# A change to a kernel

A Trainium2 kernel in Tile. Each change is traced through the code before it is run; then its result is given, and at the end why.

## The inputs

From the reference program:

~~~python
D_MODEL = 1024
BATCH = 1
SEQ = 512
DEPTH = 4
CHUNK = 64
QBLOCK = 128
ROPE_THETA = 10000.0
NORM_EPS = 1e-6
N_MIXERS = 3
A_HEADS = 8
A_QK_DIM = 64
A_V_DIM = 2 * A_QK_DIM
A_WIDTH = A_HEADS * A_V_DIM
A_QK_WIDTH = A_HEADS * 2 * A_QK_DIM
A_IN = 2 * A_QK_WIDTH + A_WIDTH + A_WIDTH
B_WIDTH = D_MODEL
B_CONV = 31
B_IN = 3 * B_WIDTH
C_HEADS = 8
C_NOPE = 128
C_ROPE = 64
C_QK = C_NOPE + C_ROPE
C_V = 128
C_Q_LORA = 256
C_KV_LORA = 128
C_WIDTH = C_HEADS * C_V
C_IN = C_Q_LORA + C_KV_LORA + C_ROPE + C_WIDTH
N_A = (DEPTH + 2) // 3
N_B = (DEPTH + 1) // 3
N_C = DEPTH // 3
DEPTH_2 = 2
GRID_W = 64
CTX_LEN = 256
N_EVEN = (DEPTH_2 + 1) // 2
N_ODD = DEPTH_2 // 2
EPS = 1e-6
CHUNK_2 = 128
D_A = D_MODEL
A_GROUPS = 8
A_GROUP_DIM = D_A // A_GROUPS
D_B = D_MODEL
HYENA_ORDER = 2
SHORT_CONV = 3
FILTER_EMB = 33
FILTER_BANDS = (FILTER_EMB - 1) // 2
FILTER_HIDDEN = 64
DECAY_TARGET = 1e-2
FAST_DECAY_PCT = 0.3
SLOW_DECAY_PCT = 1.5
HEAD_DIM = 128
N_HEADS = D_MODEL // HEAD_DIM
def setup_inputs(seed=0):
    out = dict(first_inputs(seed))
    for name, value in second_inputs(seed + 1).items():
        if name != "x":
            out[name + "_2"] = value
    return out
def setup_inputs(seed=0):
    import zlib
    import numpy as np
    out = dict(_drawn_inputs(seed))
    spreads = {}
    factors = {'b_b_in': 3.141,
     'b_conv_b': 2.937,
     'b_ln_b': 4.838,
     'c_norm_g': 4.516,
     'c_cq_norm_g': 7.579,
     'c_ckv_norm_g': 4.888,
     'c_q_norm_g': 6.356,
     'c_k_norm_g': 6.575,
     'gmlp_ln_g_2': 3.204,
     'gmlp_ln_b_2': 3.15,
     'gmlp_b_s_2': 193.39}
    for name, (base, spread) in spreads.items():
        noise = np.random.default_rng([zlib.crc32(name.encode()), seed]).standard_normal(out[name].shape)
        drawn = base * np.exp(spread * noise) if base else spread * noise
        out[name] = __import__('jax').numpy.asarray(drawn.astype(out[name].dtype))
    for name, factor in factors.items():
        out[name] = (out[name] * factor).astype(out[name].dtype)
    return out
~~~

## The kernel

This version passes the check below. Parts that the changes do not touch are left out, as marked.

~~~python
import math
from contextlib import ExitStack
from itertools import chain
import numpy as np
import concourse.bass as bass
import concourse.tile as tile
from concourse import mybir
from concourse.masks import make_identity
F32 = mybir.dt.float32
F32R = mybir.dt.float32r
BF16 = mybir.dt.bfloat16
AF = mybir.ActivationFunctionType
ALU = mybir.AluOpType
AX = mybir.AxisListType
PSUM = bass.MemoryType.PSUM
DRAM = bass.MemoryType.DRAM
P = 128
EPS = 1e-6
def f(ap):
    return ap.bitcast(F32)
class Ctx:
    pass
def setup(es, tc, A, index):
    k = Ctx()
    k.tc, k.nc, k.A, k.index = tc, tc.nc, A, index
    nc = tc.nc
    k.const = es.enter_context(tc.tile_pool(name="const", bufs=1))
    k.dram = es.enter_context(tc.tile_pool(name="dram", bufs=1, space=DRAM))
    k.psp = es.enter_context(tc.tile_pool(name="psp", bufs=1, space=PSUM))
    k.ident = k.const.tile([P, P], F32, name="ident")
    make_identity(nc, k.ident)
# ... lines 32 to 59 left out
def ps(k, tag, bufs=1, pool=None):
    return (pool or k.lps).tile([P, 512], F32, tag=tag, name=tag, bufs=bufs)
def mmps(k):
    return k.psp.tile([P, 512], F32, tag="mm", name="mm", bufs=2)
def tps(k):
    return k.psp.tile([P, 512], F32, tag="tp", name="tp", bufs=1)
def s2(k, w=512, dt=F32):
    return k.tmp.tile([P, w], dt, tag="s2", name="s2", bufs=k.s2_bufs)
def st(k, w=8, tag="st"):
    return k.st.tile([P, w], F32, tag=tag, name=tag, bufs=16)
# ... lines 70 to 72 left out
def split(k, H, L, src, act=True):
    nc = k.nc
    if act:
        nc.scalar.activation(out=H, in_=src, func=AF.Copy)
    else:
        nc.vector.tensor_copy(out=H, in_=src)
    nc.vector.tensor_tensor(out=L, in0=src, in1=f(H), op=ALU.subtract)
def wload(k, ap, n, nk, raws=None):
    nc = k.nc
    per = max(1, 1024 // n)
    out = []
    for k0 in range(0, nk, per):
        kk = min(per, nk - k0)
        if raws:
            raw = raws[k0 // per]
        else:
            raw = k.raw.tile([P, kk * n], F32, tag="raw", name="raw", bufs=k.raw_bufs)
            nc.sync.dma_start(out=raw, in_=ap[:, k0 * n:(k0 + kk) * n])
        H = k.wsp.tile([P, kk * n], F32R, tag="wh", name="wh", bufs=k.w_bufs)
        L = k.wsp.tile([P, kk * n], F32R, tag="wl", name="wl", bufs=k.w_bufs)
        split(k, H, L, raw)
        for t in range(kk):
            out.append((H[:, t * n:(t + 1) * n], L[:, t * n:(t + 1) * n]))
    return out
def together(k, calls):
    last = calls[0]()
    with k.tc.high_priority():
        for c in calls[1:]:
            i = c()
            k.tc.add_manual_dep(i.ins, last.ins.name, mybir.DependencyInfo(
                mybir.DependencyClass.NoSync, mybir.DependencyReason.DATA), reason="together")
            last = i
def cut(pair, a, n):
    return pair[0][:, a:a + n], pair[1][:, a:a + n]
def mm3(k, out, terms):
    n = len(terms)
    for i, ((sh, sl), (mh, ml)) in enumerate(terms):
        k.nc.tensor.matmul(out=out, lhsT=sh, rhs=mh, start=(i == 0), stop=False)
        k.nc.tensor.matmul(out=out, lhsT=sh, rhs=ml, start=False, stop=False)
        k.nc.tensor.matmul(out=out, lhsT=sl, rhs=mh, start=False, stop=(i == n - 1))
class Tr:
    def __init__(self, k, nk=8, n=512, pool=None, tag="T", bufs=None, per=4):
        self.pool, self.tag, self.bufs = pool or k.tpool, tag, bufs or k.t_bufs
        self.nk, self.n, self.per = nk, n, per
        self.p = [None] * (-(-nk // per))
    def piece(self, i):
        if self.p[i] is None:
            w = min(self.per, self.nk - self.per * i)
            self.p[i] = tuple(self.pool.tile([P, w, self.n], F32R, tag=self.tag, name=self.tag + c, bufs=self.bufs)
                              for c in "hl")
        return self.p[i]
    def at(self, kk, lo=0, n=None):
        h, l = self.piece(kk // self.per)
        n = self.n - lo if n is None else n
        return h[:, kk % self.per, lo:lo + n], l[:, kk % self.per, lo:lo + n]
def power(k, ss, w, mult, add, tag="st"):
    nc = k.nc
    a = st(k, w, tag)
    nc.vector.tensor_scalar(out=a, in0=ss, scalar1=mult, scalar2=add, op0=ALU.mult, op1=ALU.add)
    r = st(k, w, tag)
    nc.gpsimd.tensor_tensor(out=r, in0=a, in1=k.neghalf[:, 0:w], op=ALU.pow)
    return r
def row_rstd(k, xm, j):
    ss = st(k, 1)
    k.nc.scalar.activation(out=j, in_=xm, func=AF.Square, accum_out=ss)
    return power(k, ss, 1, 1.0 / 1024, EPS)
def norm_T(k, xm, g, T, m, b=None):
# ... lines 140 to 142 left out
    sl = slice(m * P, (m + 1) * P)
    for hf in range(2):
        hs = slice(512 * hf, 512 * hf + 512)
        if hf:
            nc.vector.tensor_scalar(out=xn[:, hs], in0=xm[:, hs], scalar1=r, scalar2=None, op0=ALU.mult)
        else:
            nc.scalar.activation(out=xn[:, hs], in_=xm[:, hs], func=AF.Copy, scale=r)
    for hf in range(2):
        t = k.nbank() if k.nbank else tps(k)
        for q in range(4):
            c = 4 * hf + q
            nc.tensor.transpose(out=t[:, q * P:(q + 1) * P], in_=xn[:, c * P:(c + 1) * P], identity=k.ident)
        H, L = T.piece(hf)
        t3 = t.rearrange("p (q t) -> p q t", q=4)
        if b is None:
            for q in range(4):
                c = 4 * hf + q
                nc.scalar.activation(out=H[:, q, sl], in_=t3[:, q], func=AF.Copy, scale=g[:, c:c + 1])
            for q in range(4):
                c = 4 * hf + q
                nc.vector.scalar_tensor_tensor(out=L[:, q, sl], in0=t3[:, q], scalar=g[:, c:c + 1], in1=f(H[:, q, sl]),
                                               op0=ALU.mult, op1=ALU.subtract)
        else:
            w3 = s2(k).rearrange("p (q t) -> p q t", q=4)
            for q in range(4):
                c = 4 * hf + q
                if hf:
                    nc.vector.tensor_scalar(out=w3[:, q], in0=t3[:, q], scalar1=g[:, c:c + 1], scalar2=b[:, c:c + 1],
                                            op0=ALU.mult, op1=ALU.add)
                else:
                    nc.scalar.activation(out=w3[:, q], in_=t3[:, q], func=AF.Identity, scale=g[:, c:c + 1],
                                         bias=b[:, c:c + 1])
            split(k, H[:, :, sl], L[:, :, sl], w3)
def tok_mm(k, T, m, w, off=0, ks=None):
    p = mmps(k)
    n = w[0][0].shape[-1]
    mm3(k, p[:, 0:n], [(T.at(off + i, m * P, P), w[i]) for i in range(len(w))])
    return p
def add_out(*a, **kw):
    for _ in add_out_steps(*a, **kw):
        pass
def add_out_steps(k, W, T, nk=8, x=None, nt=4, gate=None, after=None, order=None, off=0, lag=2):
# ... lines 185 to 187 left out
    for g in range(2):
        w = wload(k, W[g], 512, nk)
        for m in range(nt):
            if g == 0 and order:
                order(m)
            y = tok_mm(k, T, m, w, off)
# ... lines 194 to 196 left out
            else:
                t = s2(k)
# ... lines 199 to 202 left out
            yield
# ... lines 204 to 206 left out
def turns(*gens):
    gens = [(iter(g[0]), g[1]) if isinstance(g, tuple) else (iter(g), 1) for g in gens]
    while gens:
        for g in list(gens):
            for _ in range(g[1]):
                if g in gens and next(g[0], True):
                    gens.remove(g)
        yield
def run(*gens):
    for _ in turns(*gens):
        pass
class Late(list):
    def flush(self):
        now, self[:] = self[:], []
        for d in now:
            d()
def grp(w, cols):
    kk = w.shape[0] // 128
    return np.concatenate([w[:, a:b] for a, b in cols], 1).reshape(kk, 128, -1).transpose(1, 0, 2).reshape(128, -1)
def grps(w, groups):
    return np.ascontiguousarray(np.stack([grp(w, c) for c in groups]))
def col(v):
    return np.asarray(v).reshape(-1, 128).T
def rope_np(seq, dim):
    inv = (np.float32(1.0) / (np.float32(10000.0) ** (np.arange(0, dim, 2, dtype=np.float32) / np.float32(dim))))
    ang = np.arange(seq, dtype=np.float32)[:, None] * inv[None, :].astype(np.float32)
    return np.cos(ang.astype(np.float32)), np.sin(ang.astype(np.float32))
def prep(i):
    i = {n: np.asarray(v) for n, v in i.items()}
    A = {}
    vecs, index, off = ([], []), {}, [0, 0]
    def addvec(name, v, s=0):
        c = col(v)
        index[name] = (s, off[s], c.shape[1])
        vecs[s].append(c)
        off[s] += c.shape[1]
    A["x"] = np.ascontiguousarray(i["x"][0].reshape(4, 128, 1024))
# ... lines 244 to 252 stand in the diff
        addvec(f"a_sub_{j}", i["a_sub_norm_g"][j])
    A["a_qk_g"] = np.concatenate([i["a_q_norm_g"], i["a_k_norm_g"]], 1)
    A["a_lam"] = np.stack([i["a_lam_q1"], i["a_lam_k1"], i["a_lam_q2"], i["a_lam_k2"]], 1)
    c, s = rope_np(512, 64)
    A["rope"] = np.ascontiguousarray(np.stack([c, s]).reshape(2, 4, 128, 32).transpose(2, 0, 1, 3))
    A["b_in"] = grps(i["b_w_in"][0], [[(128 * c, 128 * c + 128), (1024 + 128 * c, 1152 + 128 * c)] for c in range(8)]
                     + [[(2048 + 256 * g, 2304 + 256 * g)] for g in range(4)])
    A["b_out"] = grps(i["b_w_out"][0], [[(0, 512)], [(512, 1024)]])
    for n in ("b_norm_g", "b_b_in", "b_conv_w", "b_conv_b", "b_ln_g", "b_ln_b", "c_norm_g"):
        addvec(n, i[n][0])
    wc = i["c_w_in"][0]
    A["c_in0"] = grps(wc, [[(0, 448)]])
    A["c_in1"] = grps(wc, [[(448 + 256 * g, 704 + 256 * g)] for g in range(4)])
    A["c_uq"] = grps(i["c_w_uq"][0], [[(384 * u, 384 * u + 128), (384 * u + 192, 384 * u + 320),
                                       (384 * u + 128, 384 * u + 192), (384 * u + 320, 384 * u + 384)]
# ... lines 268 to 281 left out
def second(i, A, addvec):
# ... lines 283 to 286 left out
    for l in range(2):
# ... lines 288 to 294 left out
        for p in range(6):
            A[f"f_dn_{l}_{p}"] = grps(dn[max(0, 512 * p - 256):512 * p + 256], [[(0, 512)], [(512, 1024)]])
# ... lines 297 to 334 left out
def hyena_consts(n, A):
# ... lines 336 to 345 left out
    kk = np.arange(n // 2)
    om = math.pi * (2 * kk + 1) / (2 * n)
    sg = np.where(kk % 2 == 0, 1.0, -1.0)
    mc = np.cos(np.outer(order, om))
    ms = -sg * np.sin(np.outer(order, om))
    for nm, m in (("c", mc), ("s", ms)):
        A[f"h_m{nm}_{n}"] = np.ascontiguousarray(m.reshape(n // 128, 128, n // 2).transpose(1, 0, 2).astype(f32))
    kf = np.concatenate([kk, n - 1 - kk])
    om = math.pi * (2 * kf + 1) / (2 * n)
    sg = np.where(kf % 2 == 0, 1.0, -1.0)
    th = np.outer(np.arange(n // 2) + 0.5, om)
    cp = np.cos(th) + sg * np.sin(th)
    cm = np.cos(th) - sg * np.sin(th)
# ... lines 359 to 362 left out
def sa(k, w=512, tag="sa"):
    return k.lay.tile([P, w], F32, tag=tag, name=tag, bufs=2)
def chunk_mask(k):
    mask = k.lay.tile([P, 512], F32, name="mask", bufs=1)
    k.nc.gpsimd.memset(mask, 0.0)
    k.nc.gpsimd.memset(mask[0:64, 448:512], -1e30)
    return mask
def softmax_exp(k, mask, e, s, scale, mn, sm):
    n = s.shape[-1]
    k.nc.vector.tensor_tensor_reduce(out=e, in0=s, in1=mask[:, 512 - n:512], scale=-scale, scalar=3e38, op0=ALU.add,
                                     op1=ALU.min, accum_out=mn)
    k.nc.scalar.activation(out=e, in_=e, func=AF.Exp, scale=-1.0, bias=mn, accum_out=sm)
def a_tables(k, j):
    nc, A = k.nc, k.A
    rows = s2(k)[:, 0:128]
    nc.sync.dma_start(out=rows, in_=A["a_qk_g"][j:j + 1, :].broadcast_to([P, 128]))
    C = k.lay.tile([P, 4, 2, 64], F32, tag="a_C", name="a_C", bufs=1)
    S = k.lay.tile([P, 4, 2, 64], F32, tag="a_S", name="a_S", bufs=1)
    rope = k.rope
    for t in range(2):
        for hf in range(2):
            cs = slice(32 * hf, 32 * hf + 32)
            ot = slice(32 - 32 * hf, 64 - 32 * hf)
            gown = rows[:, 64 * t + 32 * hf:64 * t + 32 * hf + 32].unsqueeze(1).to_broadcast([P, 4, 32])
            goth = rows[:, 64 * t + 32 - 32 * hf:64 * t + 64 - 32 * hf].unsqueeze(1).to_broadcast([P, 4, 32])
            nc.vector.tensor_tensor(out=C[:, :, t, cs], in0=rope[:, 0, :, :], in1=gown, op=ALU.mult)
            nc.vector.scalar_tensor_tensor(out=S[:, :, t, cs], in0=rope[:, 1, :, :], scalar=(-1.0 if hf == 0 else 1.0),
                                           in1=goth, op0=ALU.mult, op1=ALU.mult)
    return C, S
def a_lambda(k, j, lam_init):
    nc, A = k.nc, k.A
    r = s2(k)[:, 0:256].rearrange("p (a b) -> p a b", a=4)
    nc.sync.dma_start(out=r, in_=A["a_lam"][j:j + 1].broadcast_to([P, 4, 64]))
    pr = s2(k)[:, 0:128].rearrange("p (a b) -> p a b", a=2)
    s = k.lay.tile([P, 4], F32, tag="a_lams", name="a_lams", bufs=1)
    nc.vector.tensor_tensor(out=pr, in0=r[:, 0:3:2, :], in1=r[:, 1:4:2, :], op=ALU.mult)
    nc.vector.tensor_reduce(out=s[:, 0:2], in_=pr, axis=AX.X, op=ALU.add)
    nc.scalar.activation(out=s[:, 0:2], in_=s[:, 0:2], func=AF.Exp)
    nc.vector.scalar_tensor_tensor(out=s[:, 2:3], in0=s[:, 1:2], scalar=-lam_init, in1=s[:, 0:1],
                                   op0=ALU.add, op1=ALU.subtract)
    return s[:, 2:3]
def layer_a(k, j, lam_init, T, after, w0=None):
    nc, A = k.nc, k.A
    C, S = a_tables(k, j)
    nlam = a_lambda(k, j, lam_init)
    subg = k.lay.tile([P, 1], F32, tag="a_subg", name="a_subg", bufs=1)
    nc.vector.tensor_scalar(out=subg, in0=vec(k, f"a_sub_{j}"), scalar1=0.5 * (1.0 - lam_init), scalar2=None,
                            op0=ALU.mult)
# ... lines 411 to 527 stand in the diff
    nc, A = k.nc, k.A
    cw = k.lay.tile([P, 31, 8], F32, tag="b_cw", name="b_cw")
    nc.vector.tensor_scalar(out=cw, in0=vec(k, "b_conv_w").rearrange("p (t c) -> p t c", t=31), scalar1=0.5,
                            scalar2=None, op0=ALU.mult)
    hb = k.lay.tile([P, 24], F32, tag="b_hb", name="b_hb")
    nc.vector.tensor_scalar(out=hb, in0=vec(k, "b_b_in"), scalar1=0.5, scalar2=None, op0=ALU.mult)
    qb = k.lay.tile([P, 24], F32, tag="b_qb", name="b_qb")
    nc.vector.tensor_scalar(out=qb, in0=vec(k, "b_b_in"), scalar1=0.25, scalar2=None, op0=ALU.mult)
    hgb = k.lay.tile([P, 2, 8], F32, tag="b_hgb", name="b_hgb")
    nc.vector.tensor_scalar(out=hgb[:, 0], in0=vec(k, "b_ln_g"), scalar1=0.5, scalar2=None, op0=ALU.mult)
    nc.vector.tensor_scalar(out=hgb[:, 1], in0=vec(k, "b_ln_b"), scalar1=0.5, scalar2=None, op0=ALU.mult)
    bin_, cb, lg, lb = (vec(k, n) for n in ("b_b_in", "b_conv_b", "b_ln_g", "b_ln_b"))
    tok = [k.tpool.tile([P, 2, 1024], F32, tag="T", name="b_tok", bufs=k.t_bufs) for _ in range(2)]
    gate = [k.tpool.tile([P, 4, 512], F32, tag="T", name="b_gate", bufs=k.t_bufs) for _ in range(2)]
    def beside(n):
        for _ in range(n):
            next(side, None)
    def chan(w, off, pb=2):
        p = mmps(k)
        mm3(k, p, [(cut(w[kk], off, P), T.at(kk)) for kk in range(8)])
        return p
    def conv(cs, us):
        acc = [(ps(k, "b_c", 2), k.lay.tile([P, 512], F32, tag="b_p" + str(c % 2), name="b_p", bufs=1)) for c in cs]
        for t in range(31):
            for c, u, (av, ap) in zip(cs, us, acc):
# ... lines 553 to 559 left out
                else:
                    q = k.lay.tile([P, 512], F32, tag=f"b_m{c % 2}", name="b_m", bufs=4) if t else ap
                    nc.scalar.activation(out=q, in_=uk, func=AF.Copy, scale=w)
# ... lines 563 to 565 left out
        for c, (av, ap) in zip(cs, acc):
            o = k.lay.tile([P, 512], F32, tag="b_a" + str(c % 2), name="b_a", bufs=2)
            nc.vector.tensor_tensor(out=o, in0=av, in1=ap, op=ALU.add)
            sums.append(o)
        return cs, sums
    def turn(cs, accs):
        for c, acc in zip(cs, accs):
            t = ps(k, "bt", 2)
            for m in range(4):
                nc.tensor.transpose(out=t[:, m * P:(m + 1) * P], in_=acc[:, m * P:(m + 1) * P], identity=k.ident)
            for m2 in range(2):
                nc.scalar.activation(out=tok[m2][:, :, c * P:(c + 1) * P],
                                     in_=t[:, 256 * m2:256 * m2 + 256].rearrange("p (m q) -> p m q", m=2), func=AF.Copy)
    last = None
    ws = [wload(k, A["b_in"][c], 256, 8) for c in range(2)]
    for cu in range(4):
        us = []
        for c in (2 * cu, 2 * cu + 1):
            w = ws.pop(0)
            b = chan(w, P)
            th = s2(k)
            nc.scalar.activation(out=th, in_=b, func=AF.Tanh, scale=0.5, bias=hb[:, 8 + c:9 + c])
            a = chan(w, 0)
            ab = s2(k)
# ... lines 590 to 592 left out
            nc.vector.scalar_tensor_tensor(out=u[:, 30:542], in0=th, scalar=1.0, in1=ab, op0=ALU.add, op1=ALU.mult)
            us.append(u)
            ws.append(wload(k, A["b_in"][c + 2], 256, 8))
            beside(10)
            if c % 2 and last:
                turn(*last)
        last = conv((2 * cu, 2 * cu + 1), us)
    for g in range(4):
        w = ws.pop(0) if ws else wload(k, A["b_in"][8 + g], 256, 8)
        for c2 in range(2):
            c = 2 * g + c2
            p = chan(w, c2 * P)
            th = s2(k)
            nc.scalar.activation(out=th, in_=p, func=AF.Tanh, scale=0.5, bias=hb[:, 16 + c:17 + c])
            gb = s2(k)
            nc.scalar.activation(out=gb, in_=p, func=AF.Identity, scale=0.25, bias=qb[:, 16 + c:17 + c])
            nc.vector.scalar_tensor_tensor(out=gate[c // 4][:, c % 4], in0=th, scalar=1.0, in1=gb, op0=ALU.add, op1=ALU.mult)
            beside(2)
    turn(*last)
    for m in range(4):
        tm = tok[m // 2][:, m % 2]
        s6 = k.lay.tile([P, 2, 6], F32, tag="b_s6", name="b_s6", bufs=2)
        mv = st(k, 2)
# ... lines 616 to 618 left out
        r = power(k, mv[:, 1:2], 1, 1.0, EPS)
        nc.vector.tensor_scalar(out=tm, in0=tm, scalar1=mv[:, 0:1], scalar2=r, op0=ALU.subtract, op1=ALU.mult)
    for _ in side:
        pass
    O = Tr(k)
    for c in range(8):
        t = ps(k, "bt", 2)
        for m in range(4):
            nc.tensor.transpose(out=t[:, m * P:(m + 1) * P], in_=tok[m // 2][:, m % 2, c * P:(c + 1) * P],
                                identity=k.ident)
        th = s2(k)
        nc.scalar.activation(out=th, in_=t, func=AF.Tanh, scale=hgb[:, 0, c:c + 1], bias=hgb[:, 1, c:c + 1])
        z = s2(k)
        nc.scalar.activation(out=z, in_=t, func=AF.Identity, scale=lg[:, c:c + 1], bias=lb[:, c:c + 1])
        nc.vector.scalar_tensor_tensor(out=z, in0=th, scalar=1.0, in1=z, op0=ALU.add, op1=ALU.mult)
        nc.gpsimd.tensor_tensor(out=z, in0=z, in1=gate[c // 4][:, c % 4], op=ALU.mult)
        H, L = O.at(c)
        split(k, H, L, z)
    add_out(k, A["b_out"], O, after=after)
def layer_c(k, T, after):
    nc, A = k.nc, k.A
    sc = 192.0 ** -0.5
    rows = k.lay.tile([P, 2, 64], F32, tag="c_rows", name="c_rows")
    nc.sync.dma_start(out=rows, in_=A["c_rope_g"].broadcast_to([P, 2, 64]))
    C = k.lay.tile([P, 2, 4, 64], F32, tag="c_C", name="c_C")
    S = k.lay.tile([P, 2, 4, 64], F32, tag="c_S", name="c_S")
    for t in range(2):
        for hf in range(2):
            a, b = 32 * hf, 32 - 32 * hf
            nc.vector.tensor_tensor(out=C[:, t, :, a:a + 32], in0=k.rope[:, 0],
                                    in1=rows[:, t, a:a + 32].unsqueeze(1).to_broadcast([P, 4, 32]), op=ALU.mult)
            nc.vector.scalar_tensor_tensor(out=S[:, t, :, a:a + 32], in0=k.rope[:, 1],
                                           scalar=(-1.0 if hf == 0 else 1.0),
                                           in1=rows[:, t, b:b + 32].unsqueeze(1).to_broadcast([P, 4, 32]),
# ... lines 653 to 661 left out
    mask = chunk_mask(k)
    ga = [k.tpool.tile([P, 2, 1024], F32, tag="T", name="c_ga", bufs=k.t_bufs) for _ in range(2)]
    def rope(out, x, t, m, nh):
        for hf in range(2):
            a, b = 32 * hf, 32 - 32 * hf
            nc.vector.tensor_tensor(out=out[:, :, a:a + 32], in0=x[:, :, b:b + 32],
                                    in1=S[:, t, m, a:a + 32].unsqueeze(1).to_broadcast([P, nh, 32]), op=ALU.mult)
        t1 = k.lay.tile([P, nh, 64], F32, tag="c_t1", name="c_t1", bufs=2)
        nc.vector.tensor_tensor(out=t1, in0=x, in1=C[:, t, m].unsqueeze(1).to_broadcast([P, nh, 64]), op=ALU.mult)
        nc.vector.tensor_tensor(out=out, in0=out, in1=t1, op=ALU.add)
    lp = Late()
    def turn_c(m, cn, kr):
        t = tps(k)
        for q in range(3):
            nc.tensor.transpose(out=t[:, q * P:(q + 1) * P], in_=cn[:, q * P:(q + 1) * P], identity=k.ident)
        nc.tensor.transpose(out=t[:, 384:512], in_=kr.rearrange("p a b -> p (a b)"), identity=k.ident)
        sl = slice(m * P, (m + 1) * P)
        w3 = s2(k)[:, 0:384].rearrange("p (q t) -> p q t", q=3)
        nc.vector.tensor_tensor(out=w3, in0=t[:, 0:384].rearrange("p (q t) -> p q t", q=3),
                                in1=gl.unsqueeze(2).to_broadcast([P, 3, P]), op=ALU.mult)
        H, L = cT.piece(0)
        split(k, H[:, 0:3, sl], L[:, 0:3, sl], w3)
        split(k, H[:, 3, sl], L[:, 3, sl], t[:, 384:512])
    w = wload(k, A["c_in0"][0], 448, 8)
    for m in range(4):
        p = tok_mm(k, T, m, w)
        lp.flush()
        ss = st(k, 3)
        sq = s2(k)
        for i, (a, n) in enumerate(((0, 256), (256, 128), (384, 64))):
            nc.scalar.activation(out=sq[:, a:a + n], in_=p[:, a:a + n], func=AF.Square, scale=n ** -0.5,
                                 accum_out=ss[:, i:i + 1])
        r = power(k, ss, 3, 1.0, EPS)
        cn = s2(k)
        for i, (a, n) in enumerate(((0, 256), (256, 128), (384, 64))):
# ... lines 697 to 699 left out
        rope(kr[:, 0:1], cn[:, 384:448].unsqueeze(1), 1, m, 1)
        nc.vector.tensor_copy(out=kr[:, 1], in_=kr[:, 0])
        lp.append(lambda m=m, cn=cn, kr=kr: turn_c(m, cn, kr))
    lp.flush()
    O = Tr(k)
    units = {}
    def gates(g):
        w = wload(k, A["c_in1"][g], 256, 8)
        for m in range(4):
            p = tok_mm(k, T, m, w)
            th = s2(k, 256)
            nc.scalar.activation(out=th, in_=p[:, 0:256], func=AF.Tanh, scale=0.5)
            nc.vector.scalar_tensor_tensor(out=ga[m // 2][:, m % 2, 256 * g:256 * g + 256], in0=th, scalar=1.0,
                                           in1=p[:, 0:256], op0=ALU.add, op1=ALU.mult)
            yield
    def proj(u):
# ... lines 716 to 720 left out
        def turn_q(m, qn, qr):
            t = tps(k)
            for q in range(2):
                nc.tensor.transpose(out=t[:, q * P:(q + 1) * P], in_=qn[:, q * P:(q + 1) * P], identity=k.ident)
            for h in range(2):
                nc.tensor.transpose(out=t[:, (2 + h) * P:(3 + h) * P], in_=f(qr[:, h].rearrange("p a b -> p (a b)")),
                                    identity=k.ident)
            sl = slice(m * P, (m + 1) * P)
            nc.scalar.activation(out=qT[:, :, sl], in_=t[:, 0:256].rearrange("p (h t) -> p h t", h=2), func=AF.Copy,
                                 scale=qg)
            nc.scalar.activation(out=qrT[:, :, sl], in_=t[:, 256:512].rearrange("p (h t) -> p h t", h=2), func=AF.Copy)
        def turn_k(m, kn):
            t = tps(k)
            for h in range(2):
                nc.tensor.transpose(out=t[:, h * P:(h + 1) * P], in_=kn[:, h * P:(h + 1) * P], identity=k.ident)
            nc.scalar.activation(out=kT[:, :, m * P:(m + 1) * P], in_=t[:, 0:256].rearrange("p (h t) -> p h t", h=2), func=AF.Copy,
                                 scale=kg)
        w = wload(k, A["c_uq"][u], 384, 2)
        for m in range(4):
            p = tok_mm(k, cT, m, w)
            lp.flush()
            sq = s2(k)
            nc.scalar.activation(out=sq[:, 0:384], in_=p[:, 0:384], func=AF.Square)
            ss = st(k, 4)
            nc.vector.tensor_reduce(out=ss[:, 0:2], in_=sq[:, 0:256].rearrange("p (h d) -> p h d", h=2), axis=AX.X,
                                    op=ALU.add)
            nc.vector.tensor_reduce(out=ss[:, 2:4], in_=sq[:, 256:384].rearrange("p (h d) -> p h d", h=2), axis=AX.X,
                                    op=ALU.add)
            nc.vector.tensor_scalar(out=ss[:, 2:4], in0=ss[:, 2:4], scalar1=2.0, scalar2=None, op0=ALU.mult)
            r = power(k, ss, 4, 1.0 / 128, EPS)
            qn = s2(k)
            for h in range(2):
                nc.vector.tensor_scalar(out=qn[:, h * P:(h + 1) * P], in0=p[:, h * P:(h + 1) * P],
                                        scalar1=r[:, h:h + 1], scalar2=None, op0=ALU.mult)
            xr = k.lay.tile([P, 2, 64], F32, tag="c_xr", name="c_xr", bufs=2)
            nc.vector.tensor_tensor(out=xr, in0=p[:, 256:384].rearrange("p (h d) -> p h d", h=2),
                                    in1=r[:, 2:4].unsqueeze(2).to_broadcast([P, 2, 64]), op=ALU.mult)
            xo = qn[:, 256:384].rearrange("p (h d) -> p h d", h=2)
            rope(xo, xr, 0, m, 2)
            qr = k.lay.tile([P, 2, 2, 64], F32R, tag="c_qr", name="c_qr", bufs=2)
            split(k, qr[:, :, 0], qr[:, :, 1], xo)
            lp.append(lambda m=m, qn=qn, qr=qr: turn_q(m, qn, qr))
            yield
        w = wload(k, A["c_ukv"][u], 512, 1)
        for m in range(4):
            p = tok_mm(k, cT, m, w, off=2)
            lp.flush()
            sl = slice(m * P, (m + 1) * P)
            nc.scalar.activation(out=v[:, m, :], in_=p[:, 256:512], func=AF.Copy)
            ss = st(k, 2)
            sq = s2(k)
            for h in range(2):
                nc.scalar.activation(out=sq[:, h * P:(h + 1) * P], in_=p[:, h * P:(h + 1) * P], func=AF.Square,
                                     accum_out=ss[:, h:h + 1])
            r = power(k, ss, 2, 1.0 / 128, EPS)
            kn = s2(k)
# ... lines 777 to 779 left out
            lp.append(lambda m=m, kn=kn: turn_k(m, kn))
            yield
    late = Late()
    def attn(u, i):
        qT, qrT, kT, v = units[u]
        n = (i + 1) * P
        o = ps(k, "o")
        sm = st(k, 2, "sta")
        def mix(h, e):
            t = ps(k, "tq")
            for b in range(i + 1):
                nc.tensor.transpose(out=t[:, b * P:(b + 1) * P], in_=e[:, b * P:(b + 1) * P], identity=k.ident)
            wT = k.lay.tile([P, 512], F32, tag="c_wT", name="c_wT", bufs=2)
            nc.vector.tensor_copy(out=wT[:, 0:n], in_=t[:, 0:n])
            late.append(lambda: sum_up(h, wT))
        def sum_up(h, wT):
            for b in range(i + 1):
                nc.tensor.matmul(out=o[:, h * P:(h + 1) * P], lhsT=wT[:, b * P:(b + 1) * P],
# ... lines 798 to 800 left out
            rz = st(k, 2, "sta")
            nc.vector.reciprocal(out=rz, in_=sm)
            og = k.lay.tile([P, 256], F32, tag="c_og", name="c_og", bufs=2)
            for h in range(2):
                c = (2 * u + h) * P
                nc.vector.scalar_tensor_tensor(out=og[:, h * P:(h + 1) * P], in0=o[:, h * P:(h + 1) * P],
                                               scalar=rz[:, h:h + 1], in1=ga[i // 2][:, i % 2, c:c + P],
                                               op0=ALU.mult, op1=ALU.mult)
            late.append(lambda: turn(og))
        def turn(og):
            t = ps(k, "tq")
            for h in range(2):
                nc.tensor.transpose(out=t[:, h * P:(h + 1) * P], in_=og[:, h * P:(h + 1) * P], identity=k.ident)
            H, L = O.piece(u // 2)
            a = 2 * (u % 2)
            Hs, Ls = H[:, a:a + 2, i * P:n], L[:, a:a + 2, i * P:n]
            t3 = t[:, 0:256].rearrange("p (h t) -> p h t", h=2)
            nc.scalar.activation(out=Hs, in_=t3, func=AF.Copy, scale=0.5)
            nc.vector.scalar_tensor_tensor(out=Ls, in0=t3, scalar=half, in1=f(Hs), op0=ALU.mult, op1=ALU.subtract)
        for h in range(2):
            s = ps(k, "sc", 3)
# ... lines 822 to 824 left out
            mn = st(k, 1, "sta")
            e = k.lay.tile([P, 512], F32, tag="c_e", name="c_e", bufs=3)
            softmax_exp(k, mask, e[:, 0:n], s[:, 0:n], sc, mn, sm[:, h:h + 1])
            late.flush()
            late.append(lambda h=h, e=e: mix(h, e))
            yield
    def ahead(m):
        if m < 3:
            run(attn(3, m + 1))
            late.flush()
        else:
            late.flush()
            late.flush()
            late.flush()
    run(proj(0), chain(*(gates(g) for g in range(4))))
# ... lines 840 to 844 left out
def mod_setup(k, pool):
    nc = k.nc
    c = vec(k, "c2")
    th = s2(k)[:, 0:16]
# ... lines 849 to 900 left out
def mod_gate(k, pool, l, which, s, tag):
    nc = k.nc
    g = pool.tile([P, 1024], F32, tag=tag, name=tag)
    for h in range(2):
        t = tps(k)
        for b in range(4):
            c = 24 * which + 16 + 4 * h + b
            nc.tensor.transpose(out=t[:, b * P:(b + 1) * P], in_=k.modT[l][:, c:c + 1, s].to_broadcast([P, P]),
                                identity=k.ident)
# ... lines 910 to 934 left out
def hyena_filter(k, n, pool, psum, out, j):
    nc, A = k.nc, k.A
# ... lines 937 to 944 left out
    def room(tag, bufs=1):
# ... lines 946 to 948 left out
    def features():
# ... lines 950 to 955 left out
        sc = pool.tile([P, 4], F32, tag="h_sc", name="h_sc")
# ... lines 957 to 1050 left out
        nc.vector.reciprocal(out=D, in_=D)
    return features(), matrices(), groups()
def hyena_tables(k, n, pool, exact):
    nc, A = k.nc, k.A
    h = n // 2
    out = {}
    for nm, nb, w in (("f", h // P, 2 * n), ("i", n // P, 2 * h)):
        src = A[f"h_{nm}_{n}"]
        if exact:
            T = pool.tile([P, nb, w], F32, tag="h_" + nm, name="h_" + nm)
            nc.sync.dma_start(out=T, in_=src)
            out[nm] = (T, None)
        else:
            H = pool.tile([P, nb, w], F32R, tag="h_" + nm + "h", name="h_" + nm + "h")
            L = pool.tile([P, nb, w], F32R, tag="h_" + nm + "l", name="h_" + nm + "l")
# ... lines 1066 to 1072 left out
def conv_input(k, pool, psum, n, spec, o, cg, z, exact):
# ... lines 1074 to 1087 left out
    for c in range(2):
# ... lines 1089 to 1097 left out
        t3 = t[:, 0:2 * nb * P].rearrange("p (q c) -> p q c", c=P)
# ... lines 1099 to 1103 left out
def long_conv(k, pool, psum, n, tabs, D, o, cg, z, ready, exact, skip, out, then=None):
# ... lines 1105 to 1116 left out
    def forward(kt):
        p = ps(k, "uv", 2, psum)
        for s in range(2):
            ob = p[:, 256 * s:256 * s + 256]
            sl = slice(s * n + kt * P, s * n + kt * P + P)
# ... lines 1122 to 1140 left out
    def back(kt):
        for c in range(2):
            for s in range(2):
                ob = acc[c][:, h * s:h * s + h]
                sl = slice(s * h, (s + 1) * h)
# ... lines 1146 to 1173 left out
        self.n, self.xs, self.T, self.gate = n, xs, T, gate
# ... lines 1175 to 1178 left out
def gmlp(k, S, G, psum):
    nc, A = k.nc, k.A
# ... lines 1181 to 1205 left out
    for hh in range(2):
        O = Tr(k, nk=4, n=n, pool=G, tag="g_O", bufs=2)
# ... lines 1208 to 1230 left out
def hyena(k, S, pool, psum, spec, D, exact, after=None):
    nc, A = k.nc, k.A
# ... lines 1233 to 1262 left out
    for cg in range(4):
# ... lines 1264 to 1275 left out
        O = Tr(k, nk=2, n=n, pool=pool, tag="y_O", bufs=2)
# ... lines 1277 to 1281 left out
    nc, A = k.nc, k.A
# ... lines 1283 to 1313 left out
def layer_attn(k, T, Tc, gate, after, opool):
    nc, A = k.nc, k.A
    sc = 128.0 ** -0.5
    L = k.lay
# ... lines 1318 to 1321 left out
    C = L.tile([P, 2, 4, P], F32, tag="t_C", name="t_C")
    S = L.tile([P, 2, 4, P], F32, tag="t_S", name="t_S")
# ... lines 1324 to 1334 left out
    def normed(p, nh, t, m, rot):
        n = nh * P
        sq = s2(k, n)
        nc.scalar.activation(out=sq, in_=p[:, 0:n], func=AF.Square)
        ss = st(k, nh)
# ... lines 1340 to 1357 left out
    lp = Late()
# ... lines 1359 to 1370 left out
        lp.append(lambda m=m, o=o: turn_k(m, o))
# ... lines 1372 to 1388 left out
    O = Tr(k, pool=opool(), tag="t_O", bufs=4)
    scores = k.lps.tile([P, 1536], F32, name="sc")
    late = Late()
    def attn(g, i):
        o = ps(k, "o")
        sm = st(k, 4, "sta")
        def mix(h, e):
            wT = L.tile([P, 768], F32, tag="t_wT", name="t_wT", bufs=2)
            for a, n in ((0, 4), (4, 2)):
                t = tps(k) if a else ps(k, "tq")
                for b in range(n):
                    nc.tensor.transpose(out=t[:, b * P:(b + 1) * P], in_=e[:, (a + b) * P:(a + b + 1) * P],
                                        identity=k.ident)
                if a:
                    nc.vector.tensor_copy(out=wT[:, a * P:(a + n) * P], in_=t[:, 0:n * P])
                else:
                    nc.scalar.activation(out=wT[:, 0:n * P], in_=t[:, 0:n * P], func=AF.Copy)
            late.append(lambda: sum_up(h, wT))
        def sum_up(h, wT):
# ... lines 1408 to 1412 left out
            rz = st(k, 4, "sta")
            nc.vector.reciprocal(out=rz, in_=sm)
            og = L.tile([P, 512], F32, tag="t_og", name="t_og", bufs=2)
# ... lines 1416 to 1419 left out
        def turn(og):
            t = ps(k, "tq")
            for h in range(4):
                nc.tensor.transpose(out=t[:, h * P:(h + 1) * P], in_=og[:, h * P:(h + 1) * P], identity=k.ident)
            H, Lo = O.piece(g)
            sl = slice(i * P, (i + 1) * P)
            split(k, H[:, :, sl], Lo[:, :, sl], t.rearrange("p (h t) -> p h t", h=4))
# ... lines 1427 to 1459 left out
def first_block(k):
    k.raw_bufs, k.w_bufs, k.t_bufs, k.s2_bufs, k.s4_bufs = 2, 5, 8, 4, 2
    norms = ["a_norm_0", "b_norm_g", "c_norm_g", "a_norm_1"]
    with Scope(k, raw=None, wsp=None, tpool=None, tmp=None, st=None):
# ... lines 1464 to 1469 left out
                t = k.tpool.tile([P, 2, 1024], F32, tag="T", name="w_first", bufs=k.t_bufs)
# ... lines 1471 to 1476 left out
        T = Tr(k)
        for m in range(4):
            norm_T(k, k.x[:, m], vec(k, norms[0]), T, m)
            if m == 0:
                w0 = wload(k, None, 512, 8, raws)
        for i in range(4):
# ... lines 1483 to 1491 left out
                    k.nbank = lambda: ps(k, "sc", 3)
# ... lines 1493 to 1501 left out
            T = T2
def second_block(k, out):
    nc, A = k.nc, k.A
# ... lines 1505 to 1515 left out
    with Scope(k, raw=None, wsp=None, tmp=None, st=None):
        with Scope(k, side="right", cx=None):
# ... lines 1518 to 1530 left out
            T = Tr(k)
# ... lines 1532 to 1546 left out
        T = T2
        c1 = Scope(k, side="right", cx=None)
        c1.__enter__()
        T1 = Tr(k, n=256, pool=k.cx, tag="Tc", bufs=4)
        with Scope(k, lay=None, lps=PSUM):
# ... lines 1552 to 1561 left out
        T = T2
        T2 = Tr(k)
        with Scope(k, lay=None, lps=PSUM):
            turn = [0]
# ... lines 1566 to 1576 left out
        T = T2
        with Scope(k, lay=None, lps=PSUM):
# ... lines 1579 to 1602 left out
~~~

## The check

Each version is built for the chip and then run in the instruction-level simulator with its race detector on. The run must end, and the outputs must be finite and agree with the reference within bounds. A version can fail by a data race, a semaphore race, a deadlock, NaN or inf, wrong values, a read of memory that it has not written, or a refusal by the build. The simulator fills memory that was never written with NaN and refuses most reads of bytes that still belong to an earlier tile. Tile gives a tile its slot at its first write; tiles of one tag take their slots in the order in which the code first writes them, while other ready work may be reordered; a deadlock over slots is found when the kernel is built. The race detector takes semaphore waits and drains, with what follows from them, as order. Queue order serves between TensorE's matmuls and transposes, except in the row-tile case below; on another engine it does not order a compute instruction's write after an earlier compute instruction's read, whatever the distance. It also counts as data races, when nothing orders them, two engines on one PSUM bank and 32-partition quadrant, reads included; two matmuls from different row tiles of one tiling mode into one bank and quadrant; and two Pool instructions in which different Q7 cores both read or both write the same 16 partitions, the cores being counted from each operand's start partition. A wait on an engine's compute instruction covers its earlier compute instructions. Most reads of SBUF or PSUM bytes last written under another tensor's name are refused, padding included.

## Change 1, to the kernel above

~~~diff
--- before.py
+++ after.py
@@ -244,9 +244,8 @@
     for j in range(2):
         w = i["a_w_in"][j]
         gs = []
-        for u in range(4):
-            gs.append([(256 * u, 256 * u + 256), (1024 + 256 * u, 1280 + 256 * u)])
-            gs.append([(2048 + 256 * u, 2304 + 256 * u), (3072 + 256 * u, 3328 + 256 * u)])
+        for u in range(8):
+            gs.append([(1024 * p + 128 * u, 1024 * p + 128 * u + 128) for p in range(4)])
         A[f"a_in_{j}"] = grps(w, gs)
         A[f"a_out_{j}"] = grps(i["a_w_out"][j], [[(0, 512)], [(512, 1024)]])
         addvec(f"a_norm_{j}", i["a_norm_g"][j])
@@ -411,117 +410,109 @@
     O = Tr(k)
     units = {}
     mask = chunk_mask(k)
+    lp = Late()
     def proj(u):
-        qk = tuple(k.lay.tile([P, 4, 512], F32R, tag="a_qk" + c, name="a_qk" + c, bufs=1) for c in "hl")
-        v = k.lay.tile([P, 4, 256], F32, tag="a_v", name="a_v", bufs=2)
-        ga = k.lay.tile([P, 4, 256], F32, tag="a_g", name="a_g", bufs=2)
+        qk = tuple(k.lay.tile([P, 2, 512], F32R, tag="a_qk" + c, name="a_qk" + c, bufs=2) for c in "hl")
+        v = k.lay.tile([P, 4, P], F32, tag="a_v", name="a_v", bufs=2)
+        ga = k.lay.tile([P, 4, P], F32, tag="a_g", name="a_g", bufs=2)
         units[u] = (qk, v, ga)
-        w = w0 if w0 and u == 0 else wload(k, A[f"a_in_{j}"][2 * u], 512, 8)
+        def turn(m, qn):
+            tr = tps(k)
+            for q in range(2):
+                nc.tensor.transpose(out=tr[:, q * P:(q + 1) * P], in_=qn[:, q * P:(q + 1) * P], identity=k.ident)
+            sl = slice(m * P, (m + 1) * P)
+            split(k, qk[0][:, :, sl], qk[1][:, :, sl], tr[:, 0:256].rearrange("p (h t) -> p h t", h=2))
+        w = w0 if w0 and u == 0 else wload(k, A[f"a_in_{j}"][u], 512, 8)
         for m in range(4):
             p = tok_mm(k, T, m, w)
-            t2 = s2(k)
-            nc.scalar.activation(out=t2, in_=p, func=AF.Square)
-            ss = st(k, 8)
-            nc.vector.tensor_reduce(out=ss, in_=t2.rearrange("p (h d) -> p h d", h=8), axis=AX.X, op=ALU.add)
-            r = power(k, ss, 8, 1.0 / 64, EPS)
-            qn = s2(k)
+            lp.flush()
+            t2 = s2(k, 256)
+            nc.scalar.activation(out=t2, in_=p[:, 0:256], func=AF.Square)
+            ss = st(k, 4)
+            nc.vector.tensor_reduce(out=ss, in_=t2.rearrange("p (h d) -> p h d", h=4), axis=AX.X, op=ALU.add)
+            r = power(k, ss, 4, 1.0 / 64, EPS)
+            nc.scalar.activation(out=v[:, m, :], in_=p[:, 256:384], func=AF.Copy)
+            th = s2(k, 128)
+            nc.scalar.activation(out=th, in_=p[:, 384:512], func=AF.Tanh, scale=0.5)
+            nc.vector.scalar_tensor_tensor(out=ga[:, m, :], in0=th, scalar=1.0, in1=p[:, 384:512],
+                                           op0=ALU.add, op1=ALU.mult)
+            qn = k.lay.tile([P, 256], F32, tag="a_qn", name="a_qn", bufs=3)
             nc.vector.tensor_tensor(
-                out=qn.rearrange("p (h d) -> p h d", h=8), in0=p.rearrange("p (h d) -> p h d", h=8),
-                in1=r.unsqueeze(2).to_broadcast([P, 8, 64]), op=ALU.mult)
-            q4 = qn.rearrange("p (t h d) -> p t h d", t=2, h=4)
-            t24 = t2.rearrange("p (t h d) -> p t h d", t=2, h=4)
+                out=qn.rearrange("p (h d) -> p h d", h=4), in0=p[:, 0:256].rearrange("p (h d) -> p h d", h=4),
+                in1=r.unsqueeze(2).to_broadcast([P, 4, 64]), op=ALU.mult)
+            q4 = qn.rearrange("p (t h d) -> p t h d", t=2, h=2)
+            t24 = t2.rearrange("p (t h d) -> p t h d", t=2, h=2)
             for hf in range(2):
                 a, b = 32 * hf, 32 - 32 * hf
                 nc.vector.tensor_tensor(out=t24[:, :, :, a:a + 32], in0=q4[:, :, :, b:b + 32],
-                                        in1=S[:, m, :, a:a + 32].unsqueeze(2).to_broadcast([P, 2, 4, 32]), op=ALU.mult)
-            nc.vector.tensor_tensor(out=q4, in0=q4, in1=C[:, m].unsqueeze(2).to_broadcast([P, 2, 4, 64]), op=ALU.mult)
+                                        in1=S[:, m, :, a:a + 32].unsqueeze(2).to_broadcast([P, 2, 2, 32]), op=ALU.mult)
+            nc.vector.tensor_tensor(out=q4, in0=q4, in1=C[:, m].unsqueeze(2).to_broadcast([P, 2, 2, 64]), op=ALU.mult)
             nc.vector.tensor_tensor(out=qn, in0=qn, in1=t2, op=ALU.add)
-            tr = tps(k)
-            for q in range(4):
-                nc.tensor.transpose(out=tr[:, q * P:(q + 1) * P], in_=qn[:, q * P:(q + 1) * P], identity=k.ident)
-            sl = slice(m * P, (m + 1) * P)
-            split(k, qk[0][:, :, sl], qk[1][:, :, sl], tr.rearrange("p (h t) -> p h t", h=4))
+            lp.append(lambda m=m, qn=qn: turn(m, qn))
             yield
-        w = wload(k, A[f"a_in_{j}"][2 * u + 1], 512, 8)
-        for m in range(4):
-            p = tok_mm(k, T, m, w)
-            nc.scalar.activation(out=v[:, m, :], in_=p[:, 0:256], func=AF.Copy)
-            th = s2(k, 256)
-            nc.scalar.activation(out=th, in_=p[:, 256:512], func=AF.Tanh, scale=0.5)
-            nc.vector.scalar_tensor_tensor(out=ga[:, m, :], in0=th, scalar=1.0, in1=p[:, 256:512],
-                                           op0=ALU.add, op1=ALU.mult)
-            yield
+        if u == 0 or u == 7:
+            lp.flush()
     late = Late()
     def attn(u, i):
         qk, v, ga = units[u]
         n = (i + 1) * P
-        o = ps(k, "o")
-        def mix(h, e):
+        def mix(e):
             t = ps(k, "tq", 2)
+            o = ps(k, "o")
             for b in range(i + 1):
                 nc.tensor.transpose(out=t[:, b * P:(b + 1) * P], in_=e[:, 1, b * P:(b + 1) * P], identity=k.ident)
             wT = sa(k)
             nc.scalar.activation(out=wT[:, 0:n], in_=t[:, 0:n], func=AF.Copy)
             for b in range(i + 1):
-                nc.tensor.matmul(out=o[:, h * P:(h + 1) * P], lhsT=wT[:, b * P:(b + 1) * P],
-                                 rhs=v[:, b, h * P:(h + 1) * P], start=(b == 0), stop=(b == i))
-            if h == 0:
-                return
-            ss = st(k, tag="sta", w= 2)
-            for h in range(2):
-                sq = sa(k, 128, "sa1")
-                nc.scalar.activation(out=sq, in_=o[:, h * P:(h + 1) * P], func=AF.Square, accum_out=ss[:, h:h + 1])
-            r = power(k, ss, 2, 1.0 / 128, EPS, "sta")
-            og = sa(k, 256, "sa2")
-            for h in range(2):
-                nc.vector.scalar_tensor_tensor(out=og[:, h * P:(h + 1) * P], in0=o[:, h * P:(h + 1) * P],
-                                               scalar=r[:, h:h + 1], in1=ga[:, i, h * P:(h + 1) * P],
-                                               op0=ALU.mult, op1=ALU.mult)
-            late.append(lambda: turn(og))
+                nc.tensor.matmul(out=o[:, 0:P], lhsT=wT[:, b * P:(b + 1) * P], rhs=v[:, b], start=(b == 0), stop=(b == i))
+            ss = st(k, tag="sta", w=1)
+            sq = sa(k, 128, "sa1")
+            nc.scalar.activation(out=sq, in_=o[:, 0:P], func=AF.Square, accum_out=ss)
+            r = power(k, ss, 1, 1.0 / 128, EPS, "sta")
+            og = sa(k, 128, "sa2")
+            nc.vector.scalar_tensor_tensor(out=og, in0=o[:, 0:P], scalar=r, in1=ga[:, i], op0=ALU.mult, op1=ALU.mult)
+            late.append((lambda: turn(og)) if u == 7 else lambda: late.append(lambda: turn(og)))
         def turn(og):
             t = ps(k, "tq", 2)
-            for h in range(2):
-                nc.tensor.transpose(out=t[:, h * P:(h + 1) * P], in_=og[:, h * P:(h + 1) * P], identity=k.ident)
-            H, L = O.piece(u // 2)
-            a = 2 * (u % 2)
-            Hs, Ls = H[:, a:a + 2, i * P:n], L[:, a:a + 2, i * P:n]
-            t3 = t[:, 0:256].rearrange("p (h t) -> p h t", h=2)
-            nc.scalar.activation(out=Hs, in_=t3, func=AF.Copy, scale=subg)
-            nc.vector.scalar_tensor_tensor(out=Ls, in0=t3, scalar=subg, in1=f(Hs), op0=ALU.mult, op1=ALU.subtract)
-        for h in range(2):
-            e = k.lay.tile([P, 2, 512], F32, tag="e", name="e", bufs=3)
-            mn = st(k, tag="sta", w= 2)
-            sm = st(k, tag="sta", w= 2)
-            sc = k.lps.tile([P, 2, 512], F32, tag="sc", name="sc", bufs=1)
-            calls = []
-            for j, (a, b) in enumerate(((0, 0), (0, 1), (1, 0))):
-                for m in (1, 0):
-                    r = slice(64 * m, 64 * m + 64)
-                    calls.append(lambda j=j, m=m, q=qk[a][r, h, i * P:n], kk=qk[b][r, 2 + h, 0:n]: nc.tensor.matmul(
-                        out=sc[:, m, 0:n], lhsT=q, rhs=kk, start=(j == 0), stop=(j == 2)))
-            together(k, calls)
-            for m in range(2):
-                softmax_exp(k, mask, e[:, m, 0:n], sc[:, m, 0:n], 0.125, mn[:, m:m + 1], sm[:, m:m + 1])
-            rz = st(k, tag="sta", w= 2)
-            nc.vector.reciprocal(out=rz, in_=sm)
-            c1 = st(k, tag="sta", w= 1)
-            nc.vector.tensor_tensor(out=c1, in0=rz[:, 1:2], in1=nlam, op=ALU.mult)
-            nc.vector.tensor_scalar(out=e[:, 0, 0:n], in0=e[:, 0, 0:n], scalar1=rz[:, 0:1], scalar2=None, op0=ALU.mult)
-            nc.vector.scalar_tensor_tensor(out=e[:, 1, 0:n], in0=e[:, 1, 0:n], scalar=c1, in1=e[:, 0, 0:n],
-                                           op0=ALU.mult, op1=ALU.add)
-            late.flush()
-            late.append(lambda h=h, e=e: mix(h, e))
-            yield
+            nc.tensor.transpose(out=t[:, 0:P], in_=og, identity=k.ident)
+            H, L = O.piece(u // 4)
+            Hs, Ls = H[:, u % 4, i * P:n], L[:, u % 4, i * P:n]
+            nc.scalar.activation(out=Hs, in_=t[:, 0:P], func=AF.Copy, scale=subg)
+            nc.vector.scalar_tensor_tensor(out=Ls, in0=t[:, 0:P], scalar=subg, in1=f(Hs), op0=ALU.mult, op1=ALU.subtract)
+        e = k.lay.tile([P, 2, 512], F32, tag="e", name="e", bufs=3)
+        mn = st(k, tag="sta", w=2)
+        sm = st(k, tag="sta", w=2)
+        sc = k.lps.tile([P, 2, 512], F32, tag="sc", name="sc", bufs=1)
+        calls = []
+        for c, (a, b) in enumerate(((0, 0), (0, 1), (1, 0))):
+            for m in (1, 0):
+                r = slice(64 * m, 64 * m + 64)
+                calls.append(lambda c=c, m=m, q=qk[a][r, 0, i * P:n], kk=qk[b][r, 1, 0:n]: nc.tensor.matmul(
+                    out=sc[:, m, 0:n], lhsT=q, rhs=kk, start=(c == 0), stop=(c == 2)))
+        together(k, calls)
+        for m in range(2):
+            softmax_exp(k, mask, e[:, m, 0:n], sc[:, m, 0:n], 0.125, mn[:, m:m + 1], sm[:, m:m + 1])
+        rz = st(k, tag="sta", w=2)
+        nc.vector.reciprocal(out=rz, in_=sm)
+        c1 = st(k, tag="sta", w=1)
+        nc.vector.tensor_tensor(out=c1, in0=rz[:, 1:2], in1=nlam, op=ALU.mult)
+        nc.vector.tensor_scalar(out=e[:, 0, 0:n], in0=e[:, 0, 0:n], scalar1=rz[:, 0:1], scalar2=None, op0=ALU.mult)
+        nc.vector.scalar_tensor_tensor(out=e[:, 1, 0:n], in0=e[:, 1, 0:n], scalar=c1, in1=e[:, 0, 0:n],
+                                       op0=ALU.mult, op1=ALU.add)
+        late.flush()
+        late.append(lambda: mix(e))
+        yield
     def ahead(m):
         if m < 3:
-            run(attn(3, m + 1))
+            run(attn(7, m + 1))
+            late.flush()
         else:
-            late.flush()
-            late.flush()
+            for _ in range(3):
+                late.flush()
     run(proj(0))
-    for u in range(3):
+    for u in range(7):
         run(chain(*(attn(u, i) for i in range(4)), proj(u + 1)))
-    run(attn(3, 0))
+    run(attn(7, 0))
     add_out(k, A[f"a_out_{j}"], O, after=after, order=ahead)
 TAPS_POOL = 12
 def layer_b(k, T, after, side):
~~~

### Trace

1. The hunks in order.
- `prep`: `a_in_{j}` becomes eight groups, one per head. Each has four 128-column runs (q, k, v, gate) at stride 1024.
- `layer_a`: adds `lp = Late()`.
- `proj`: `a_qkh`/`a_qkl` go from `[P, 4, 512]` with one slot to `[P, 2, 512]` with two. `a_v`/`a_g` shrink to `[P, 4, P]`. The transposes and the split move into `turn(m, qn)`, queued on `lp`. `a_qn` is a new tag with 3 slots. One `wload` per head replaces two per pair.
- `attn`: one head per call, `o` is allocated inside `mix`, and `og` becomes 128 wide. For `u != 7`, `turn` is delayed by one more flush.
- The score loop index `j` becomes `c`.
- `ahead` and the driver loops run to head 7, with `lp.flush()` after `proj` only for `u == 0 or u == 7`.

2. Is the weight layout right? Group u takes columns `1024*p + 128*u` for p = 0..3. The old groups took q at 256u, k at 1024+256u, v at 2048+256u and gate at 3072+256u, so the four bases agree. Each group still has 512 columns and 8 k-blocks, so there are eight groups of `[128, 4096]`, and `w0` with n = 512 matches `wload(..., 512, 8)`. How `raws` is loaded is left out; its printed use has an unchanged shape.

3. Shapes in `proj`: `p[:, 0:256]` is q then k, each two sub-heads of 64. `ss` is 4 wide and `r.unsqueeze(2)` gives `[P, 4, 64]`. `q4` is `[P, 2, 2, 64]`, and the `S` and `C` broadcasts `[P, 2, 2, 32]` and `[P, 2, 2, 64]` fit. `t2` is 256 wide, fully rewritten by the two `hf` halves before the add into `qn`. v sits at 256:384 and the gate at 384:512, matching p = 2, 3. The power operation on Pool reads SBUF tiles only. These shapes hold.

4. Are the score operands legal? `q=qk[a][r, 0, i * P:n]` takes index 0 (q), and `kk=qk[b][r, 1, 0:n]` takes index 1 (k). Both use rows 0:64 or 64:128, so each pair shares its start partition. The two row tiles write `sc[:, 0]` and `sc[:, 1]`. Each is 512 fp32, or 2 KiB, so the row tiles are in different banks, as the Trainium skill's PSUM page requires. The index `c` gives start at 0 and stop at 2.

5. `late` and the `sa2` slots. At a middle head, the flush in attn n+1 runs mix n, which writes og n and queues the delaying lambda. Flush n+2 queues turn n and runs mix n+1. Flush n+3 runs turn n first and mix n+2 afterwards. At most two `og` are live when the third is first written, and `bufs=2` covers that.

6. The tail. After attn(7,0), `late` is [turn(6,2), delay(6,3), mix(7,0)]. `ahead(0)` runs attn(7,1), whose flush does turn(6,2), makes turn(6,3) pending and runs mix(7,0), which queues turn(7,0) directly. The following flush runs turn(6,3), turn(7,0) and mix(7,1). So `tok_mm` for m = 0 has every head. `ahead(1)` and `ahead(2)` flush turn(7,1) and turn(7,2) before m = 1 and 2 need them... this must be checked by order. In `ahead(1)`, the flush inside attn(7,2) runs turn(7,1), then m = 1 is read. In `ahead(2)`, attn(7,3) flushes turn(7,2). In `ahead(3)`, three flushes finish turn(7,3), mix(7,3) having run in `ahead(2)`. That ordering holds.

7. `v` and `ga` lifetimes: mix(u,3) runs in attn(u+1,0) and reads `v` of u, with two slots holding u and u+1. The tile of u+2 is first written in proj(u+2), after that. This holds too.

8. Does `lp` write all of `qk` before `attn` reads it? For u = 0:
- m = 0: the flush is empty, and turn 0 is queued.
- m = 1: turn 0 runs.
- m = 2: turn 1 runs.
- m = 3: turn 2 runs, and turn 3 is queued.
- At the end, `if u == 0 or u == 7: lp.flush()` runs turn 3. Columns 0:512 are written, and attn(0,0..3) has its operands.

9. For u = 1, proj(1) runs last in `run(chain(*(attn(u, i) for i in range(4)), proj(u + 1)))` with u = 0. Counting parentheses, `range(4))` closes the starred generator, so `proj(u + 1)` is a further argument of `chain`, not a second generator for `turns`. The sequence is therefore strictly attn(0,0), (0,1), (0,2), (0,3), then proj(1). In proj(1), m = 1, 2, 3 run turns 0, 1, 2, and turn 3 is queued. The final `if` is false for u = 1, so `lp` still holds turn(3) of head 1.

10. The next loop trip is u = 1: attn(1,0), (1,1), (1,2), (1,3), and only then proj(2). Does anything in `attn` flush `lp`? It calls `late.flush()` only, a different list; `mix` and `turn` touch only `late`. attn(1,0) to attn(1,2) read columns up to 384, all written. attn(1,3) has n = 512: `q=qk[a][r, 0, 384:512]` and `kk=qk[b][r, 1, 0:512]`. Columns 384:512 of both planes of `a_qkh` and `a_qkl` are written only by turn(3) of head 1, which is traced at `lp.flush()` after the first `tok_mm` of proj(2).

11. Can the scheduler move that write ahead of the read? Dependencies follow traced order: the matmul is recorded first and the split later, so the split becomes a write after a read and must wait. What lies in those bytes? Head 1 is the second allocation of `a_qkh`/`a_qkl`, and with `bufs=2` it takes the slot head 0 did not use. In this layer no `a_qk` tile wrote its columns 384:512. They are either never written, or left by a tile of an earlier scope. Heads 2 to 6 have the same gap, with bytes from the tile two heads earlier. proj(7) is flushed and safe.

12. `a_qn` slots: at most one pending `qn` plus the current one against 3 slots, so no slot deadlock arises. After head 1's late turn in proj(2) at m = 0, the tile of head 2 is first written at m = 1 into head 0's slot, whose readers are all issued. No cycle appears.

13. Forecast: the one fault found is certain on every schedule. The score matmuls of attn(1,3) read columns 384:512 of head 1's `qk` tiles before `turn(3)` writes them, since `lp` is flushed only at heads 0 and 7 while the chain puts proj(u+1) after all of attn(u). This should be met as a read of memory that was not written or belongs to another tile. If the bytes are fresh and the read is let through, NaN would follow, which ranks second. Wrong values rank below that.

Verdict before the run: it reads memory that it has not written, or goes out of bounds (chance of passing: 3 in 100).

### Result

The version read memory that it had not written, or went out of bounds.

~~~text
RuntimeError: Attempt to read data for sbuf tensor a_qkh_628 (id: 119) accessed memory that's uninitialized
~~~

## Trying a fix

Step 10 found it: a_qkh_628 in the message matches the tag `a_qkh`, whose columns 384:512 for head 1 still await `turn(3)`. The message names no head. The condition on `u` is the faulty line; each head needs its flush before its own attention reads columns 384:512.

~~~diff
--- before.py
+++ after.py
@@ -451,6 +451,5 @@
             lp.append(lambda m=m, qn=qn: turn(m, qn))
             yield
-        if u == 0 or u == 7:
-            lp.flush()
+        lp.flush()
     late = Late()
     def attn(u, i):
~~~

Every `proj(u)` now ends by writing its fourth column block, so all four `attn(u, i)` calls read filled `qk` planes. Heads 0 and 7 already ran this way. No tile or slot is added; one `tp` bank and three `a_qn` slots still serve one pending turn. What remains is a fault hidden behind the first read, in the later heads, the tail or the value bounds; the orders recounted there hold. Chance of passing: 90 in 100.

The patched version passed the check.

The patched version passed in the simulator; it was not run on a chip. The run confirms the cure: each head's fourth `split` now precedes its own `attn` reads. It gives up the wait of heads 1 to 6's turn(3) behind a later `tok_mm`; the earlier blocks keep theirs. By the code, a flush of `lp` in `attn` just before the score calls at i = 3 was another place; it was not tried. Which head raised the error stays inferred.

## Why change 1 failed

A read is protected only by writes traced before it; a write still on a deferred list when the read is traced is ordered after it. Before the change, `proj` traced the transposes and the `split` inside its own loop over m, ahead of each `yield`, so nothing was pending when `attn` began.

By the code, a chip would be harmed: the last 128 positions of heads 1 to 6 would be scored from foreign bytes (not run).

The trace in hindsight. The forecast was right. Step 10 decided it: `attn` flushes only `late`. Steps 8 and 9 supply the flush count and the chain order; recounted, both hold, as do the `late` sequence of steps 5 and 6 and the slots of step 12. On step 11's doubt the message gives only its wording: the bytes of the tensor named are reported as uninitialized, not as an earlier tile's, and the head is not named. Step 13 is too broad where it says that `lp` is flushed only at heads 0 and 7: every `proj` also flushes it after each `tok_mm`, and only the flush at the end was limited to those heads. How `raws` is loaded, in step 2, rested on left-out lines; the patched version's pass agrees with that reading.

To carry over. When a change queues the writes of a tile on a deferred list, find the flush that runs the last queued write for a middle loop trip as well as the first and last, and check that it is traced before the first read of the bytes which that write fills.
